# A change to a kernel

A Trainium2 kernel in raw Bass. Each change is traced through the code before it is run; then its result is given, and at the end why.

## The inputs

From the reference program:

~~~python
D_MODEL = 1024
BATCH = 1
SEQ = 512
DEPTH = 2
CHUNK = 64
NORM_EPS = 1e-6
L2_EPS = 1e-6
D_FF = 2816
MACARON_WEIGHT = 0.5
DN_HEADS = 4
DN_HEAD_DIM = 128
DN_WIDTH = DN_HEADS * DN_HEAD_DIM
CONV_K = 4
SWA_Q_HEADS = 8
SWA_KV_HEADS = 2
SWA_GROUP = SWA_Q_HEADS // SWA_KV_HEADS
SWA_HEAD_DIM = 64
SWA_Q_WIDTH = SWA_Q_HEADS * SWA_HEAD_DIM
SWA_KV_WIDTH = SWA_KV_HEADS * SWA_HEAD_DIM
SWA_WINDOW = 128
WINDOW_CHUNKS = SWA_WINDOW // CHUNK
ROPE_THETA = 10000.0
MIX_SPLIT_SIZES = (DN_WIDTH, DN_WIDTH, DN_WIDTH, DN_WIDTH, DN_HEADS, DN_HEADS,
                   SWA_Q_WIDTH, SWA_KV_WIDTH, SWA_KV_WIDTH, D_MODEL, D_MODEL)
MIX_IN_WIDTH = sum(MIX_SPLIT_SIZES)
kernel_name = "hybrid_gdn_swa_macaron_block"
_drawn_inputs = setup_inputs
def setup_inputs(seed: int = 0) -> dict:
    key = jax.random.key(seed)
    ks = jax.random.split(key, 24)
    f32 = jnp.float32
    def dense(k, fan_in, fan_out):
        return jax.random.normal(k, (DEPTH, fan_in, fan_out), f32) * fan_in ** -0.5
    def gain(k, n):
        return 1.0 + 0.02 * jax.random.normal(k, (DEPTH, n), f32)
    dt = jnp.exp(jax.random.uniform(ks[10], (DEPTH, DN_HEADS), f32, math.log(1e-3), math.log(1e-1)))
    return {
        "x": jax.random.normal(ks[0], (BATCH, SEQ, D_MODEL), f32),
        "ffn1_pre_norm": gain(ks[1], D_MODEL),
        "ffn1_w_in": dense(ks[2], D_MODEL, 2 * D_FF),
        "ffn1_w_out": dense(ks[3], D_FF, D_MODEL),
        "ffn1_post_norm": gain(ks[4], D_MODEL),
        "mix_pre_norm": gain(ks[5], D_MODEL),
        "mix_w_in": dense(ks[6], D_MODEL, MIX_IN_WIDTH),
        "dn_conv_w": jax.random.normal(ks[7], (DEPTH, CONV_K, 3 * DN_WIDTH), f32) * CONV_K ** -0.5,
        "dn_a_log": jnp.log(jax.random.uniform(ks[8], (DEPTH, DN_HEADS), f32, 1.0, 16.0)),
        "dn_dt_bias": dt + jnp.log(-jnp.expm1(-dt)),
        "dn_out_norm": gain(ks[9], DN_HEAD_DIM),
        "swa_sinks": jax.random.normal(ks[11], (DEPTH, SWA_Q_HEADS), f32),
        "w_branch_a": dense(ks[12], DN_WIDTH, D_MODEL),
        "w_branch_b": dense(ks[13], SWA_Q_WIDTH, D_MODEL),
        "mix_w_out": dense(ks[14], D_MODEL, D_MODEL),
        "mix_post_norm": gain(ks[15], D_MODEL),
        "ffn2_pre_norm": gain(ks[16], D_MODEL),
        "ffn2_w_in": dense(ks[17], D_MODEL, 2 * D_FF),
        "ffn2_w_out": dense(ks[18], D_FF, D_MODEL),
        "ffn2_post_norm": gain(ks[19], D_MODEL),
    }
def setup_inputs(seed=0):
    import zlib
    import numpy as np
    out = dict(_drawn_inputs(seed))
    spreads = {}
    factors = {'ffn1_post_norm': 2.955,
     'dn_out_norm': 8.839,
     'swa_sinks': 8.0,
     'ffn2_pre_norm': 4.145,
     'ffn2_post_norm': 16.281,
     'mix_post_norm': 3.0}
    for name, (base, spread) in spreads.items():
        noise = np.random.default_rng([zlib.crc32(name.encode()), seed]).standard_normal(out[name].shape)
        drawn = base * np.exp(spread * noise) if base else spread * noise
        out[name] = jnp.asarray(drawn.astype(out[name].dtype))
    for name, factor in factors.items():
        out[name] = (out[name] * factor).astype(out[name].dtype)
    return out
~~~

## The kernel

This version passes the check below. Parts that the changes do not touch are left out, as marked.

~~~python
import concourse.bass as bass
from concourse import mybir
from contextlib import ExitStack
DEPTH, SEQ, D, FF = 2, 512, 1024, 2816
P = 128
KT = D // P
FT = FF // P
TT = SEQ // P
CH = 64
NCH = SEQ // CH
H = 4
EPS = 1e-6
DK_SCALE = float(P) ** -0.5
SWA_SCALE = float(CH) ** -0.5
RING = 4
RAWS = 2
A_CHUNKS = (FT // 2) * (KT // 2)
B_CHUNKS = 24
M_CHUNKS = 56
LAYER_CHUNKS = 2 * (A_CHUNKS + B_CHUNKS) + M_CHUNKS
CHUNK_A = (0, A_CHUNKS + B_CHUNKS + M_CHUNKS)
CHUNK_M = A_CHUNKS + B_CHUNKS
M_UNITS = 36 * 4 + 4 * 2 + 16 * 4
LAYER_UNITS = 2 * 4 * (A_CHUNKS + B_CHUNKS) + M_UNITS
UNIT_A = (0, 4 * (A_CHUNKS + B_CHUNKS) + M_UNITS)
UNIT_M = 4 * (A_CHUNKS + B_CHUNKS)
M_TILES = 38 + 16 + 8
FFN_TILES = 2 * FT + KT
LAYER_TILES = 2 * FFN_TILES + M_TILES
TILE_A = (0, FFN_TILES + M_TILES)
TILE_M = FFN_TILES
HALVES = range(16, 20)
def ends(L, n):
    return L == DEPTH - 1 and n == 2
def out_ks(i):
    return (i,) if i < 2 else (2 * i - 2, 2 * i - 1)
def m_unit(j):
    return UNIT_M + (4 * j if j < 16 else 64 + 2 * (j - 16) if j < 20 else 72 + 4 * (j - 20))
G_PRE, G_POST = (0, 16), (8, 24)
G_MIXPRE, G_MIXPOST = 32, 40
C_CONV = 48
C_ONORM = 96
C_ALOG, C_DT, C_SINK = 97, 101, 105
C_BA = 109
NPAR = C_BA + 64
K_ID, K_ONE, K_TRI, K_STRICT, K_ROT = (P * i for i in range(5))
# ... lines 47 to 49 left out
K_LEV = K_I8 + 8
LEVELS = (4, 5)
TOP = LEVELS[-1]
K_UP, K_BLK = K_LEV + 64 * len(LEVELS), K_LEV + 64 * len(LEVELS) + 64
NCONST = K_BLK + 64
SB = 16
def mix_steps():
    s = {j: [] for j in range(M_CHUNKS)}
    s[3] = [("xnorm",), ("evac", 0), ("evac", 1), ("evac", 2), ("ba",), ("evac", 3), ("conv", 0)]
    s[4] = [("bat",), ("gprep",), ("silu", 0), ("conv", 1)]
    s[5] = [("gsum",), ("conv", 2), ("silu", 1)]
    s[6] = [("conv", 3), ("silu", 2), ("decay", 0), ("decay", 1)]
    s[7] = [("evac", 4), ("evac", 5), ("evac", 6), ("evac", 7), ("silu", 3), ("off", 0), ("off", 1), ("conv", 4)]
    s[8] = [("ktr", 0), ("ktr", 1), ("conv", 5), ("silu", 4)]
    s[9] = [("ktr", 2), ("ktr", 3), ("knorm",), ("conv", 6), ("silu", 5)]
    s[10] = [("conv", 7), ("silu", 6), ("kk", 0), ("kk", 1)]
    s[11] = [("evac", 8), ("evac", 9), ("evac", 10), ("evac", 11), ("silu", 7), ("kk", 2), ("kk", 3), ("conv", 8)]
    s[12] = [("diag",), ("conv", 9), ("silu", 8)]
    s[13] = [("conv", 10), ("silu", 9), ("lst", 0)]
    s[14] = [("conv", 11), ("silu", 10), ("lst", 1), ("solve",)]
    s[15] = [("evac", 12), ("evac", 13), ("evac", 14), ("evac", 15), ("silu", 11), ("lst", 2)]
    s[16] = [("lst", 3), ("lq",), ("rope", 0), ("rope", 1)]
    s[17] = [("rope", 2), ("rope", 3), ("vtr", 0), ("vtr", 1), ("amask",)]
    s[18] = [("qk", 0), ("qk", 1), ("inv1", 0), ("inv1", 1), ("vtr", 2)]
    s[19] = [("evac", 16), ("evac", 17), ("qk", 2), ("qk", 3), ("invp", 0, 4), ("invp", 1, 4), ("vtr", 3), ("rope", 4)]
    s[20] = [("invd", 0, 4), ("invd", 1, 4), ("vwin", 0), ("vwin", 1)]
    s[21] = [("invp", 0, 5), ("invp", 1, 5)]
    s[22] = [("invd", 0, 5), ("invd", 1, 5), ("sc", 0)]
    s[23] = [("evac", i) for i in range(18, 22)] + [("zcp",), ("vx", 0), ("vx", 1)]
    s[24] = [("zx", 0), ("zx", 1)]
    s[25] = [("wt", 0), ("wt", 1)]
    s[26] = [("wt", 2), ("wt", 3)]
    for n in range(NCH):
        if n:
            s[22 + n].append(("sc", n))
        s[23 + n].append(("pt", n))
        s[24 + n].append(("pv", n))
    for t in range(TT):
        s[25 + 3 * t].append(("sv", t))
        s[26 + 3 * t].append(("so", t))
        s[27 + 3 * t].append(("on", t))
        s[28 + 3 * t].append(("otr", t))
    for i in range(4):
        s[24 + i].append(("zsilu", i))
    for g in range(4):
        s[27 + 4 * g] = [("evac", 22 + 4 * g + i) for i in range(4)] + s[27 + 4 * g]
    s[37] += [("ybs", 0), ("ybs", 1)]
    s[38] += [("ybs", 2), ("ybs", 3)]
    s[40] += [("yas", 0)]
    s[41] += [("evac", 38 + i) for i in range(4)] + [("yas", 1)]
    s[42] += [("yas", 2)]
    for b, j in enumerate((43, 45, 47)):
# ... lines 102 to 104 left out
MIX_STEPS = mix_steps()
# ... lines 106 to 140 left out
def count_uses():
    seen, use = {b: 0 for b in (2, 3, 4, 5, 6, 7)}, {}
    for j in range(M_CHUNKS):
        for step in MIX_STEPS[j]:
            for b in banks_of(step):
                use[step, b] = seen[b]
                seen[b] += 1
    for h in range(1, 4):
        use[("lst", h), 5] = use[("lst", 0), 5]
    return use, seen
USE, USES = count_uses()
def block_cols(v, lev, odd):
    s = 1 << lev
    names = " ".join("pabcd"[:len(v.shape) - 1])
    w = v.rearrange(f"{names} (n o s) -> {names} n o s", o=2, s=s)
    return w[:, :, odd, :] if len(v.shape) == 2 else w[:, :, :, odd, :]
def half_cols(v, lev):
    return v.rearrange("p (c n s) -> p c n s", c=8, s=1 << lev)
class Signal:
    def __init__(self, handle, per, grant=0):
        self.h, self.per, self.grant = handle, per, grant
    def at(self, layer, n):
        return layer * self.per + (n + self.grant)
def trunk(nc, wstream, xT, par, consts, rope, out):
    f32, f32r = mybir.dt.float32, mybir.dt.float32r
    ALU, ACT, AX = mybir.AluOpType, mybir.ActivationFunctionType, mybir.AxisListType
    ctx = ExitStack()
    with ctx:
        kb = 1024
        base = -(-nc.sbuf_base // 32) * 32
        top = nc.sbuf_usable_end
        def at(name, shape, off, dt=f32):
            return nc.alloc_sbuf_tensor_at(name, shape, dt, offset=base + int(off))
        X_AT, HHI_AT, HLO_AT = 0, 16 * kb, 60 * kb
# ... lines 175 to 184 left out
        free = [198 * kb]
        def small(name, cols, dt=f32):
            off = free[0]
            free[0] += -(-cols // 8) * 32
            return at(name, [P, cols], off, dt)
# ... lines 190 to 202 left out
        mx, mneg, sm, es, rden = (small(n, 8) for n in ("mx", "mneg", "sm", "es", "rden"))
# ... lines 204 to 211 left out
        Z = at("Z", [P, 16, CH], 48 * kb)
        S = at("S", [P, H, P], 48 * kb)
# ... lines 214 to 222 left out
        NN = at("NN", [P, 16, P], 60 * kb)
        o = at("o", [P, TT, H, P], 60 * kb)
        Zt = at("Zt", [P, 16, CH], 68 * kb)
        kte = at("kte", [P, TT, H, P], 72 * kb)
        cv = at("cv", [P, 4, 516], 80 * kb)
        sq = at("sq", [P, NCH, 4, CH], 80 * kb)
        sk = at("sk", [P, SEQ], 88.5 * kb)
        vwin = at("vwin", [P, NCH, P], 90.5 * kb)
        sv = at("sv", [P, SEQ], 94.5 * kb)
        pexp = at("pexp", [P, 4, P], 94.5 * kb)
        pT = at("pT", [P, 4, P], 96.5 * kb)
        skz = at("skz", [P, 2, SEQ], 98.5 * kb)
        rcs = at("rcs", [P, 2, SEQ], 144 * kb)
        Cs01 = at("Cs01", [P, 16, CH], 148 * kb)
        z = at("z", [P, H, SEQ], 144 * kb)
        gates = at("gates", [P, 16, SEQ], 72 * kb)
# ... lines 239 to 243 left out
        ps = ctx.enter_context(nc.psum_tensor("ps", [P, 8 * SEQ], f32))
        def bank(b, lo=0, n=SEQ, p0=0, p1=P):
            return ps[p0:p1, b * SEQ + lo:b * SEQ + lo + n]
        x_home = nc.dram_tensor("x_home", [P, KT, SEQ], f32).ap()
        dg_home = nc.dram_tensor("dg_home", [8, 16, SB, SB], f32).ap()
        sol_home = nc.dram_tensor("sol_home", [8, 16, SB, SB], f32).ap()
        def sem(name, per, grant=0):
            return Signal(ctx.enter_context(nc.semaphore(name)), per, grant)
# ... lines 252 to 278 left out
        pool_link = sem("pool_link", POOL_LINKS)
        pe_begun, pool_begun = sem("pe_begun", 0), sem("pool_begun", 0)
        misc = {b: sem(f"misc{b}", USES[b]) for b in USES}
# ... lines 282 to 323 left out
        p_norm = sem("p_norm", 8)
# ... lines 325 to 339 left out
        ident, ones = con[:, K_ID:K_ID + P], con[:, K_ONE:K_ONE + P]
        i64 = con[:, K_I64:K_I64 + 64]
        def chunks(v):
            return v.rearrange("p (n c) -> p n c", c=CH)
        def attn_in(i):
            return sq[:, :, i, :] if i < 4 else chunks(sk[:, :])
        def many(v, n):
            return v.rearrange("p (a c) -> p a c", a=1).to_broadcast([P, n, 64])
        def pc(layer, col, n=1):
            return prm[:, bass.ds(layer * NPAR + col, n)]
        ROW = {"x0": 0, "y0": 1, "x1": 2, "y1": 3, "x2": 4, "y2": 5}
        block = ctx.enter_context(nc.Block())
        @block.sync
        def _(sp):
# ... lines 354 to 360 left out
            sp.dma_start(raw[:, 0, :], wstream[2]).then_inc(raw_ready[2].h, 16)
            def load(L, c, cols=1024, s=0):
                s = (s + 3) % RING
                sp.wait_ge(split_done.h, split_done.at(L, c + 3 - RAWS + 1))
                sp.dma_start(raw[:, s % RAWS, 0:cols], wstream[L * LAYER_CHUNKS + (c + 3)][:, 0:cols]).then_inc(raw_ready[s].h, 16)
            def ffn(L, f):
                with sp.Fori(0, FT // 2) as it:
                    for s in range(4):
                        load(L, it * 4 + (CHUNK_A[f] + s), s=s)
                for i in range(B_CHUNKS):
                    load(L, CHUNK_A[f] + A_CHUNKS + i, 512 if i + 3 in (12, 13) else 1024, s=i % RING)
# ... lines 372 to 395 left out
        def _(pe):
            pe.sem_inc(gemm_done.h, 16)
            def mm3(o, s, w, bhi, blo, first, last):
                lh, ll = whi[:, s, w * P:(w + 1) * P], wlo[:, s, w * P:(w + 1) * P]
                pe.matmul(o, lh, bhi, start=first, stop=False)
                pe.matmul(o, lh, blo, start=False, stop=False)
                return pe.matmul(o, ll, bhi, start=False, stop=last)
            def first_chunk(L, c, s, outs, u0, bank_free):
                pe.wait_ge(split_done.h, split_done.at(L, c + 1))
                for i in range(2):
                    pe.wait_ge(u_lo.h, u_lo.at(L, u0 + 2 * s + i + 1))
                    for m, o in enumerate(outs):
                        if s == 0 and i == 0:
                            pe.wait_ge(tile_read.h, tile_read.at(L, bank_free + m + 1))
                        k = 2 * s + i
                        last = mm3(o, s, i * len(outs) + m, uhi[:, k, :], ulo[:, k, :], k == 0, k == KT - 1)
                        if i:
                            last.then_inc(gemm_done.h, 1)
            def chunk(L, c, s, outs, ks, bhi, blo, k0, kn, before=None):
                pe.wait_ge(split_done.h, split_done.at(L, c + 1))
                for m, o in enumerate(outs):
                    if before is not None:
                        before(m)
                    for i, k in enumerate(ks):
                        last = mm3(o, s, i * len(outs) + m, bhi[:, k, :], blo[:, k, :], k == k0, k == kn - 1)
                    last.then_inc(gemm_done.h, 1)
            def stat(acc, o):
                for t in range(TT):
                    last = pe.matmul(o[:, t:t + 1], acc[:, t * P:(t + 1) * P], ones[:, 0:1], start=True, stop=True)
                return last
            def row(r, o):
                for t in range(TT):
                    last = pe.matmul(o[:, t * P:(t + 1) * P], r[:, t:t + 1].to_broadcast([P, P]), ident, start=True, stop=True)
                return last
            def x_stat(L, n):
                pe.wait_ge(con_in.h, 16)
                pe.wait_ge(x_added.h, x_added.at(L, 7 * n))
                stat(tmp[:, 5, :], bank(7)).then_inc(stat_done.h, 1)
            def x_row(L, n):
                pe.wait_ge(rc_done.h, rc_done.at(L, ROW[f"x{n}"] + 1))
                row(rcx, bank(7)).then_inc(row_done.h, 1)
            def y_norm(L, n):
                pe.wait_ge(y_added.h, y_added.at(L, 7 * n + 7))
                pe.wait_ge(y7_out.h, y7_out.at(L, n + 1))
                stat(tmp[:, 2, :], bank(7)).then_inc(stat_done.h, 1)
                pe.wait_ge(rc_done.h, rc_done.at(L, ROW[f"y{n}"] + 1))
                row(rc, bank(7)).then_inc(row_done.h, 1)
# ... lines 443 to 445 left out
                        def before(m, s=s):
                            if s == 0:
                                if norm and m == 0:
                                    pe.wait_ge(tile_read.h, tile_read.at(L, TILE_A[f]))
                                    x_stat(L, 2 * f)
                                if norm and m == 2:
                                    x_row(L, 2 * f)
                                if norm and m == 3:
                                    pe.wait_ge(r_ready.h, r_ready.at(L, ROW[f"x{2 * f}"] + 1))
                                elif not (norm and m == 0):
                                    pe.wait_ge(tile_read.h, tile_read.at(L, it * 4 + (TILE_A[f] - 8 + m + 1)))
# ... lines 457 to 470 left out
                        def before(m, i=i, ks=ks):
                            if i == 0:
                                pe.wait_ge(tile_read.h, tile_read.at(L, tb - 8 + 4 * grp + m + 1))
                            if m == 0 and grp == 0:
                                pe.wait_ge(h_lo.h, h_lo.at(L, f * FT + ks[-1] + 1))
                        chunk(L, 12 * grp + (CHUNK_A[f] + A_CHUNKS + i), i % RING, outs, ks, hhi, hlo, 0, FT, before)
                y_norm(L, 2 * f)
            def use(L, step, b):
                pe.wait_ge(misc_out[b].h, misc_out[b].at(L, USE[step, b]))
            def done(ins, b):
                ins.then_inc(misc[b].h, 1)
            def free_of_waits():
                pe.sem_inc(pe_begun.h, 1)
            def mixer(L):
                def got(step, b):
                    pe.wait_ge(misc_out[b].h, misc_out[b].at(L, USE[step, b] + 1))
                def half(v, a, i):
                    return v[CH * a:CH * a + CH, i, :]
                def do(step):
# ... lines 490 to 583 left out
                    elif k in ("ktr", "vtr"):
                        t, b = step[1], banks_of(step)[0]
                        use(L, step, b)
                        pe.wait_ge(silu_done.h, silu_done.at(L, 8 if k == "vtr" else 4))
                        for h in range(H):
                            src = kq[:, 0, h, t * P:(t + 1) * P] if k == "ktr" else vT[:, h, t * P:(t + 1) * P]
# ... lines 590 to 645 left out
                    elif k == "pt":
                        n = step[1]
                        w = P if n else CH
                        use(L, step, 6)
                        pe.wait_ge(p_norm.h, p_norm.at(L, n + 1))
                        free_of_waits()
                        for b4 in range(4):
                            last = pe.transpose(bank(6, b4 * P, P, 0, w), pexp[:, b4, 0:w], ident)
                        done(last, 6)
                    elif k == "pv":
                        n = step[1]
                        w = P if n else CH
                        use(L, step, 7)
                        got(("pt", n), 6)
                        free_of_waits()
                        for gg in range(2):
# ... lines 662 to 716 left out
                        def before(m, j=j, i=i, g0=g0):
                            if i == 0:
                                prev = (g0 + m - 4 if g0 <= 16 else 14 + m if g0 == 18 and m > 1 else 16 + m if g0 == 18 else g0 + m - 4)
                                pe.wait_ge(tile_read.h, tile_read.at(L, TILE_M + prev + 1 if g0 else TILE_M - 8 + m + 1))
                                if g0 == 18 and m > 1:
                                    pe.wait_ge(misc_out[m].h, misc_out[m].at(L, USES[m]))
# ... lines 723 to 726 left out
                        def before(m, grp=grp, i=i):
                            if i == 0:
                                pe.wait_ge(tile_read.h, tile_read.at(L, TILE_M + 38 + 4 * grp + m - 4 + 1))
                            if m == 0 and grp % 2 == 0:
                                pe.wait_ge(ys_lo.h, ys_lo.at(L, 4 * (grp // 2) + 2 * i + 2))
# ... lines 732 to 734 left out
                        def before(m, grp=grp, i=i):
                            if i == 0 and grp == 1:
                                pe.wait_ge(tile_read.h, tile_read.at(L, TILE_M + 50 + m + 1))
                            if i == 0 and grp == 0:
                                pe.wait_ge(misc_out[4 + m].h, misc_out[4 + m].at(L, USES[4 + m]))
                            if m == 0 and grp == 0:
                                pe.wait_ge(mg_lo.h, mg_lo.at(L, 2 * i + 2))
# ... lines 742 to 750 left out
        def _(act):
            def split(s, slot_free, cols=1024):
                act.wait_ge(raw_ready[s].h, slot_free[0])
                act.wait_ge(gemm_done.h, slot_free[1])
                act.activation(whi[:, s, 0:cols], raw[:, s % RAWS, 0:cols], ACT.Copy).then_inc(hi_done.h, 1)
            def turn(L, c4):
                return L * (LAYER_CHUNKS // RING * 16) + c4
            linked = [0]
            def link(L, ins):
                linked[0] += 1
                ins.then_inc(act_link.h, 1)
                act.wait_ge(act_link.h, act_link.at(L, linked[0]))
            def x_parts(L, n, k, gain, first=False):
                if not first:
                    act.wait_ge(x_new.h, x_new.at(L, 8 * n + k + 1))
                act.activation(uhi[:, k, :], x[:, k, :], ACT.Copy, scale=gain).then_inc(u_hi.h, 1)
                if k >= 2:
                    act.wait_ge(x_added.h, max(k - 2, 1) if first else x_added.at(L, 7 * n + max(k - 2, 1)))
                act.activation(tmp[:, k % 2, :], x[:, k, :], ACT.Square).then_inc(sq_done.h, 1)
            def y_squares(L, n, unit, ms_):
                for m in ms_:
                    r = (m + 4) % 8
                    act.wait_ge(gemm_done.h, gemm_done.at(L, unit + m % 4 + 1))
                    if r >= 2:
                        act.wait_ge(y_added.h, y_added.at(L, 7 * n + max(r - 2, 1)))
                    act.activation(tmp[:, m % 2, :], bank(m), ACT.Square).then_inc(sq_done.h, 1)
                    if m == 7:
                        act.activation(tmp[:, 3, :], bank(7), ACT.Copy).then_inc(y7_out.h, 1)
            def r_copy(L, name, scale):
                act.wait_ge(row_done.h, row_done.at(L, ROW[name] + 1))
                act.activation(rrow[:, :], bank(7), ACT.Copy, scale=scale).then_inc(r_ready.h, 1)
            def boundary(L, n, scale):
                r_copy(L, f"y{n}", scale)
                if ends(L, n):
                    return
                for k in range(KT):
                    gain = pc(L, G_MIXPRE + k) if n == 0 else pc(L, G_PRE[1] + k) if n == 1 else pc(L + 1, G_PRE[0] + k)
                    x_parts(L, n, k, gain)
            def group_out(L, f, it):
                for i in range(2):
                    act.wait_ge(tile_read.h, tile_read.at(L, it * 4 + (TILE_A[f] + 2 * i + 1)))
                    act.activation(tmp[:, 4 + i, :], tmp[:, i, :], ACT.Tanh, scale=0.5).then_inc(ff_tanh.h, 1)
                for i in range(2):
                    act.wait_ge(ff_h.h, ff_h.at(L, it * 2 + (f * FT + i + 1)))
                    act.activation(hhi[:, bass.ds(it * 2 + i, 1), :].rearrange("p a s -> p (a s)") if not isinstance(it, int)
                                   else hhi[:, 2 * it + i, :], tmp[:, 2 + i, :], ACT.Copy, scale=0.5).then_inc(h_hi.h, 1)
            def ffn(L, f):
                def slot(it, s):
                    s3 = (s + 3) % RING
                    t = (CHUNK_A[f] + s + 3) // RING
                    split(s3, (turn(L, it * 16 + 16 * (t + 1)), gemm_done.at(L, it * 16 + (UNIT_A[f] + 4 * s))))
# ... lines 802 to 822 left out
            def mixer(L):
                def ready(step, b):
                    act.wait_ge(misc[b].h, misc[b].at(L, USE[step, b] + 1))
                def do(step):
                    k = step[0]
                    if k == "xnorm":
                        act.activation(bab[:, :].rearrange("p (k c) -> p k c", c=16)[:, :, 0:8], pc(L, C_BA, 64).rearrange("p (k c) -> p k c", c=8),
                                       ACT.Copy).then_inc(ba_hi.h, 1)
                        act.activation(ealog[:, :], pc(L, C_ALOG, 4), ACT.Exp).then_inc(ea_done.h, 1)
                        r_copy(L, "x1", 1.0)
                    elif k == "conv":
# ... lines 834 to 845 left out
                    elif k == "gprep":
# ... lines 847 to 849 left out
                        for t in range(TT):
                            act.activation(beta[:, 4 * t:4 * t + 4], ba[:, 8 * t:8 * t + 4], ACT.Tanh, scale=0.5)
                        act.activation(ga_t[:, :], ga_t[:, :], ACT.Ln, bias=1.0).then_inc(g_act.h, 1)
                    elif k == "gsum":
                        ready(step, 5)
                        act.activation(exs[:, :], bank(5, 0, 48), ACT.Exp).then_inc(misc_out[5].h, 1)
                    elif k == "decay":
                        i = step[1]
# ... lines 858 to 861 left out
                        act.activation(attnT[0:CH, 8 * i:8 * i + 8, 0:CH], src[0:CH, :, :], ACT.Exp)
                        act.activation(attnT[CH:P, 8 * i:8 * i + 8, CH:P], src[CH:P, :, :], ACT.Exp).then_inc(misc_out[6 + i].h, 1)
                    elif k == "off":
                        i = step[1]
                        ready(step, 4 + i)
                        src = bank(4 + i, 0, SEQ, 0, CH).rearrange("p (a c) -> p a c", c=CH)
                        act.activation(NN[0:CH, 8 * i:8 * i + 8, CH:P], src, ACT.Exp)
                        act.activation(attnT[0:CH, 8 * i:8 * i + 8, CH:P], src, ACT.Exp).then_inc(misc_out[4 + i].h, 1)
                    elif k == "ktr":
                        t, b = step[1], banks_of(step)[0]
# ... lines 872 to 892 left out
                    elif k == "zcp":
                        for i in range(2):
                            for b in banks_of(("invd", i, TOP)):
                                act.wait_ge(misc_out[b].h, misc_out[b].at(L, USE[("invd", i, TOP), b] + 1))
                        act.wait_ge(zf_zero.h, zf_zero.at(L, 1))
                        act.activation(Zf[0:CH, :, 0:CH], Z[0:CH, :, :], ACT.Copy)
# ... lines 899 to 922 left out
                        act.activation(wneg[:, :, t * P:(t + 1) * P], bank(b).rearrange("p (h c) -> p h c", c=P), ACT.Copy,
                                       scale=-1.0).then_inc(misc_out[b].h, 1)
                    elif k == "sc":
                        n = step[1]
                        w = P if n else CH
                        act.wait_ge(sc_max.h, sc_max.at(L, n + 1))
                        if n:
                            act.wait_ge(misc[6].h, misc[6].at(L, USE[("pt", n - 1), 6] + 1))
                        act.activation(es[:, 0:4], mneg[:, 4:8], ACT.Exp).then_inc(es_done.h, 1)
                        for b4 in range(4):
                            last = act.activation(pexp[:, b4, 0:w], bank(5, b4 * P, w), ACT.Exp, bias=mneg[:, b4:b4 + 1],
                                                  scale=SWA_SCALE, accum_out=sm[:, b4:b4 + 1])
                        last.then_inc(misc_out[5].h, 1)
                    elif k == "pt":
                        n = step[1]
                        w = P if n else CH
                        ready(step, 6)
                        if n:
                            act.wait_ge(misc[7].h, misc[7].at(L, USE[("pv", n - 1), 7] + 1))
                        act.activation(pT[0:w, :, :], bank(6, 0, SEQ, 0, w).rearrange("p (a c) -> p a c", c=P),
                                       ACT.Copy).then_inc(misc_out[6].h, 1)
# ... lines 944 to 948 left out
                    elif k == "so":
                        t = step[1]
                        if t:
# ... lines 952 to 955 left out
                            last.then_inc(misc_out[7].h, 1)
                        act.wait_ge(misc_out[6].h, misc_out[6].at(L, USE[step, 6] + 1))
                        if t:
                            act.wait_ge(sso_done.h, sso_done.at(L, t))
# ... lines 960 to 973 left out
                    elif k == "ybs":
                        t = step[1]
                        if t == 0:
                            act.wait_ge(misc_out[6].h, misc_out[6].at(L, USE[("so", TT - 1), 6] + 1))
                        act.activation(ybhi[:, t, :], yb[:, t, :], ACT.Copy).then_inc(ys_hi.h, 1)
                    elif k == "yas":
                        h = step[1]
                        if h == 0:
                            act.wait_ge(misc_out[4].h, misc_out[4].at(L, USE[("otr", TT - 1), 4] + 1))
                        act.activation(yahi[:, h, :].rearrange("p (t c) -> p t c", c=P), o[:, :, h, :], ACT.Copy, scale=0.5).then_inc(ys_hi.h, 1)
                    elif k == "evac" and step[1] >= 46:
# ... lines 985 to 1012 left out
        def _(dve):
# ... lines 1014 to 1018 left out
            def link(L, ins):
                linked[0] += 1
                ins.then_inc(dve_link.h, 1)
                dve.wait_ge(dve_link.h, dve_link.at(L, linked[0]))
            def split(L, c, s, cols=1024):
                dve.wait_ge(hi_done.h, hi_done.at(L, c + 1))
                dve.tensor_tensor(wlo[:, s, 0:cols], raw[:, s % RAWS, 0:cols], whi[:, s, 0:cols].bitcast(f32), ALU.subtract) \
                   .then_inc(split_done.h, 1)
            def u_part(L, n, k, gain, first=False):
                dve.wait_ge(u_hi.h, k + 1 if first else u_hi.at(L, 8 * n + k + 1))
                dve.scalar_tensor_tensor(ulo[:, k, :], x[:, k, :], gain, uhi[:, k, :].bitcast(f32), ALU.mult, ALU.subtract) \
                   .then_inc(u_lo.h, 1)
            def y_sums(L, n, ms_):
                for m in ms_:
                    r = (m + 4) % 8
                    if r == 0:
                        continue
                    dve.wait_ge(sq_done.h, sq_done.at(L, 16 * n + r + 1))
                    if r > 1:
                        dve.wait_ge(y_added.h, y_added.at(L, 7 * n + r - 1))
                    dve.tensor_tensor(tmp[:, 2, :], tmp[:, 2 if r > 1 else 0, :], tmp[:, m % 2, :], ALU.add).then_inc(y_added.h, 1)
            def x_sum(L, n, k, first=False):
                dve.wait_ge(sq_done.h, k + 1 if first else sq_done.at(L, 16 * n + 8 + k + 1))
                if k > 1:
                    dve.wait_ge(x_added.h, k - 1 if first else x_added.at(L, 7 * n + k - 1))
                dve.tensor_tensor(tmp[:, 5, :], tmp[:, 5 if k > 1 else 0, :], tmp[:, k % 2, :], ALU.add).then_inc(x_added.h, 1)
            def mean(L, name, src, cols, scale):
                dve.wait_ge(stat_done.h, stat_done.at(L, ROW[name] + 1))
                if ROW[name]:
                    dve.wait_ge(rc_done.h, rc_done.at(L, ROW[name]))
                dve.tensor_scalar(ms[:, 0:cols], src, scale, EPS, ALU.mult, ALU.add).then_inc(ms_done.h, 1)
            def boundary(L, n):
                mean(L, f"y{n}", bank(7, 0, 4), 4, 1.0 / D)
# ... lines 1052 to 1055 left out
                def gain(k):
                    return pc(L, G_MIXPRE + k) if n == 0 else pc(L, G_PRE[1] + k) if n == 1 else pc(L + 1, G_PRE[0] + k)
# ... lines 1058 to 1097 left out
                def group(it, odd):
                    for s in range(4):
                        split(L, it * 4 + (CHUNK_A[f] + s + 3), (s + 3) % RING)
                    group_out(L, f, it, odd)
# ... lines 1102 to 1113 left out
            def mixer(L):
                def ready(step, b):
                    dve.wait_ge(misc[b].h, misc[b].at(L, USE[step, b] + 1))
                def got(step, b):
                    dve.wait_ge(misc_out[b].h, misc_out[b].at(L, USE[step, b] + 1))
                def cols(v, lo, n, w, p0=0, p1=P):
                    return v[p0:p1, lo:lo + n].rearrange("p (a c) -> p a c", c=1).to_broadcast([p1 - p0, n, w])
                def do(step):
# ... lines 1122 to 1261 left out
                    elif k == "solve":
                        dve.wait_ge(tri_in.h, tri_in.at(L, 16))
                        dve.wait_ge(sol_init.h, sol_init.at(L, 1))
                        X = sol[:, 0:SB * SB].rearrange("p (i j) -> p i j", j=SB)
# ... lines 1266 to 1291 left out
                    elif k == "ktr":
# ... lines 1293 to 1297 left out
                        dve.tensor_tensor(kte[:, t, :, :], src, cols(exs, 4 * t, 4, P), ALU.mult)
                        dve.tensor_tensor(ktl[:, t, :, :], src, cols(exs, 16 + 4 * t, 4, P), ALU.mult).then_inc(misc_out[b].h, 1)
                    elif k == "rope":
                        i, b = step[1], banks_of(step)[0]
# ... lines 1302 to 1312 left out
                    elif k == "sc":
                        n = step[1]
                        w = P if n else CH
                        ready(step, 5)
                        link(L, dve.reduce_max(mx[:, 0:4], bank(5).rearrange("p (a c) -> p a c", c=P)[:, :, 0:w], AX.X))
                        link(L, dve.scalar_tensor_tensor(mx[:, 4:8], mx[:, 0:4], SWA_SCALE, pc(L, C_SINK, 4), ALU.mult, ALU.max))
                        link(L, dve.tensor_scalar(mneg[:, 0:4], mx[:, 4:8], -1.0, None, ALU.mult))
                        dve.tensor_tensor(mneg[:, 4:8], pc(L, C_SINK, 4), mneg[:, 0:4], ALU.add).then_inc(sc_max.h, 1)
                        dve.wait_ge(es_done.h, es_done.at(L, n + 1))
                        got(step, 5)
                        link(L, dve.tensor_tensor(rden[:, 0:4], sm[:, 0:4], es[:, 0:4], ALU.add))
                        link(L, dve.reciprocal(rden[:, 4:8], rden[:, 0:4]))
                        dve.tensor_tensor(pexp[:, :, 0:w], pexp[:, :, 0:w], cols(rden, 4, 4, w), ALU.mult).then_inc(p_norm.h, 1)
                    elif k == "sv":
                        t = step[1]
                        ready(step, 4)
                        dve.wait_ge(w_done.h, w_done.at(L, 1))
                        dve.tensor_tensor(vn[:, :, :], bank(4).rearrange("p (h d) -> p h d", d=P), cols(wcol, 4 * t, 4, P), ALU.mult) \
                           .then_inc(misc_out[4].h, 1)
                    elif k == "so":
# ... lines 1333 to 1349 left out
                        else:
                            got(step, 7)
                            dve.tensor_tensor(o[:, t, :, :], src, tmp[:, 2, :].rearrange("p (h d) -> p h d", d=P), ALU.add) \
                               .then_inc(misc_out[6].h, 1)
                    elif k == "on":
                        t = step[1]
                        dve.wait_ge(sso_done.h, sso_done.at(L, t + 1))
                        dve.scalar_tensor_tensor(mo[:, 4 * t:4 * t + 4], sso[:, 4 * t:4 * t + 4], 1.0 / P, eqs[:, 4 * t:4 * t + 4],
                                                 ALU.mult, ALU.add).then_inc(mo_done.h, 1)
                    elif k == "otr":
                        t, b = step[1], 4
                        dve.wait_ge(ro_done.h, ro_done.at(L, t + 1))
                        dve.tensor_tensor(o[:, t, :, :], o[:, t, :, :], cols(ro, 4 * t, 4, P), ALU.mult).then_inc(on_done.h, 1)
                        ready(step, 4)
                        dve.wait_ge(z_done.h, z_done.at(L, 4))
                        dve.scalar_tensor_tensor(o[:, t, :, :], bank(4).rearrange("p (h d) -> p h d", d=P), pc(L, C_ONORM),
                                                 z[:, :, t * P:(t + 1) * P], ALU.mult, ALU.mult).then_inc(misc_out[4].h, 1)
                    elif k == "zsilu":
                        i = step[1]
                        dve.wait_ge(z_tanh.h, z_tanh.at(L, i + 1))
# ... lines 1370 to 1408 left out
        def _(pool):
# ... lines 1410 to 1412 left out
            linked = [0]
            def power(L, name, dst, cols):
                pool.wait_ge(ms_done.h, ms_done.at(L, ROW[name] + 1))
                pool.tensor_tensor(dst[:, 0:cols], ms[:, 0:cols], neghalf[:, 0:cols], ALU.pow).then_inc(rc_done.h, 1)
            def mixer(L):
                def do(step):
# ... lines 1419 to 1421 left out
                    elif k == "knorm":
                        pool.wait_ge(msk_done.h, msk_done.at(L, 1))
                        pool.tensor_tensor(rinv[:, :], msk[:, :], half[:, :], ALU.pow).then_inc(rinv_done.h, 1)
                        pool.wait_ge(w_done.h, w_done.at(L, 1))
                        for i in range(2):
                            pool.wait_ge(misc_out[6 + i].h, misc_out[6 + i].at(L, USE[("decay", i), 6 + i] + 1))
                            pool.wait_ge(misc_out[4 + i].h, misc_out[4 + i].at(L, USE[("off", i), 4 + i] + 1))
                        w = wcol[:, :].rearrange("p (a c) -> p a c", c=1).to_broadcast([P, 16, CH])
                        pool.tensor_tensor(NN[:, :, 0:CH], NN[:, :, 0:CH], w, ALU.mult).then_inc(pool_link.h, 1)
                        pool.wait_ge(pool_link.h, pool_link.at(L, 1))
                        pool.tensor_tensor(NN[0:CH, :, CH:P], NN[0:CH, :, CH:P], w[0:CH, :, :], ALU.mult).then_inc(n_masked.h, 1)
                    elif k == "amask":
                        for i in range(2):
                            pool.wait_ge(misc_out[6 + i].h, misc_out[6 + i].at(L, USE[("decay", i), 6 + i] + 1))
                        pool.tensor_tensor(attnT[0:CH, :, 0:CH], attnT[0:CH, :, 0:CH], many(con[:, K_TRI64:K_TRI64 + 64], 16)[0:CH, :, :],
                                           ALU.mult).then_inc(pool_link.h, 1)
                        pool.wait_ge(pool_link.h, pool_link.at(L, 3))
                        pool.tensor_tensor(attnT[CH:P, :, CH:P], attnT[CH:P, :, CH:P], many(con[:, K_TRI64:K_TRI64 + 64], 16)[CH:P, :, :],
                                           ALU.mult).then_inc(a_masked.h, 1)
                        pool.wait_ge(a_masked.h, a_masked.at(L, 1))
                    elif k == "zcp":
                        for i in range(2):
                            for b in banks_of(("invd", i, TOP)):
                                pool.wait_ge(misc_out[b].h, misc_out[b].at(L, USE[("invd", i, TOP), b] + 1))
                        pool.memset(Zf[:, :, 0:CH], 0.0).then_inc(zf_zero.h, 1)
                    elif k == "on":
# ... lines 1448 to 1450 left out
                    elif k == "diag":
                        for i in range(2):
                            s8 = slice(8 * i, 8 * i + 8)
                            for t in (2 * i, 2 * i + 1):
                                b = banks_of(("kk", t))[0]
                                pool.wait_ge(misc_out[b].h, misc_out[b].at(L, USE[("kk", t), b] + 1))
                            pool.tensor_tensor(Cs[:, s8, :], NN[:, s8, 0:CH], many(con[:, K_UP:K_UP + 64], 8), ALU.mult).then_inc(c_done.h, 1)
                        pool.memset(sol[:, :], 0.0).then_inc(pool_link.h, 1)
                        pool.wait_ge(pool_link.h, pool_link.at(L, 2))
                        pool.memset(sol[:, :].rearrange("p (i k) -> p i k", k=SB + 1)[:, :, 0:1], 1.0).then_inc(sol_init.h, 1)
                    elif k == "invp":
                        i, lev = step[1], step[2]
                        s8 = slice(8 * i, 8 * i + 8)
                        if lev == LEVELS[0]:
                            if i == 0:
                                pool.wait_ge(z1_done.h, z1_done.at(L, 2))
                        else:
                            last = ("invp", i, lev - 1)
                            b = banks_of(last)[0]
                            pool.wait_ge(misc[b].h, misc[b].at(L, USE[last, b] + 1))
                        pool.tensor_tensor(Cs[:, s8, :], NN[:, s8, 0:CH], many(con[:, K_LEV + 64 * (lev - LEVELS[0]):][:, 0:64], 8),
                                           ALU.mult).then_inc(c_done.h, 1)
                        if lev > LEVELS[0]:
                            used = ("invd", i, lev - 1)
                            pool.wait_ge(misc[banks_of(used)[1]].h, misc[banks_of(used)[1]].at(L, USE[used, banks_of(used)[1]] + 1))
                            pool.sem_inc(pool_begun.h, 1)
                        pool.memset(Pm[:, s8, :], 0.0).then_inc(p_zero.h, 1)
# ... lines 1478 to 1488 left out
                pool.dma_start(x_home, x[:, :, :]).then_inc(x_out.h, 16)
                pool.dma_start(rcs[:, :, :], rope).then_inc(rope_in.h, 16)
                pool.memset(cv[:, :, 0:3], 0.0).then_inc(pad_zero.h, 1)
                pool.memset(attnT[:, :, 0:CH], 0.0).then_inc(a_zero.h, 1)
# ... lines 1493 to 1509 left out
DVE_LINKS = 100
ACT_LINKS = 2
POOL_LINKS = 3
def constants():
# ... lines 1514 to 1536 left out
    rope = np.stack([np.tile(np.cos(ang), (4, 1)), np.tile(np.sin(ang), (4, 1))], 1)
    return c, np.ascontiguousarray(rope.astype(np.float32))
def lay_out(a):
# ... lines 1540 to 1543 left out
    for l in range(DEPTH):
        c = [l * LAYER_CHUNKS]
        def put(w, k, tiles):
            b = np.stack([w[P * kk:P * kk + P, t] for kk in k for t in tiles], 1)
            ws[c[0], :, :b.shape[1] * P] = b.reshape(P, -1)
            c[0] += 1
        def ffn(w_in, w_out):
            for g in range(FT // 2):
                tiles = [np.arange(o + P * (2 * g + i), o + P * (2 * g + i) + P) for i in range(2) for o in (0, FF)]
                for s in range(4):
                    put(w_in, (2 * s, 2 * s + 1), tiles)
            for g in range(2):
                tiles = cols(512 * (1 - g), 4)
                for i in range(12):
                    put(w_out, out_ks(i), tiles)
        def cols(o, n):
            return [np.arange(o + P * m, o + P * m + P) for m in range(n)]
        ffn(a["ffn1_w_in"][l], a["ffn1_w_out"][l])
# ... lines 1562 to 1582 left out
        conv = a["dn_conv_w"][l]
# ... lines 1584 to 1595 left out
def kernel(**inputs):
# ... lines 1597 to 1602 left out
    con, rope = constants()
# ... lines 1604 to 1606 left out
    for name, v in (("wstream", ws), ("xT", xT), ("par", par), ("con", con), ("rope", rope)):
        arrays[f"in_{name}_dram"] = v
        args.append(nc.dram_tensor(f"in_{name}_dram", v.shape, _mybir.dt.from_np(v.dtype), kind="ExternalInput").ap())
    args.append(nc.dram_tensor("out_0_dram", (P, KT, SEQ), _mybir.dt.float32, kind="ExternalOutput").ap())
    trunk(nc, *args)
    r = _run(nc, [arrays], core_ids=[0])
    got = r.results[0]["out_0_dram"]
    return _np.ascontiguousarray(got.transpose(1, 0, 2).reshape(D, SEQ).T)[None]
~~~

## The check

Each version is built for the chip and then run in the instruction-level simulator with its race detector on. The run must end, and the outputs must be finite and agree with the reference within bounds. A version can fail by a data race, a semaphore race, a deadlock, NaN or inf, wrong values, a read of memory that it has not written, or a refusal by the build. The simulator fills memory that was never written with NaN and refuses most reads of bytes that still belong to an earlier tile.

## Change 1, to the kernel above

~~~diff
--- before.py
+++ after.py
@@ -59,7 +59,7 @@
     s[4] = [("bat",), ("gprep",), ("silu", 0), ("conv", 1)]
     s[5] = [("gsum",), ("conv", 2), ("silu", 1)]
     s[6] = [("conv", 3), ("silu", 2), ("decay", 0), ("decay", 1)]
-    s[7] = [("evac", 4), ("evac", 5), ("evac", 6), ("evac", 7), ("silu", 3), ("off", 0), ("off", 1), ("conv", 4)]
+    s[7] = [("evac", 4), ("evac", 5), ("evac", 6), ("evac", 7), ("silu", 3), ("off", 0), ("off", 1), ("amask",), ("conv", 4)]
     s[8] = [("ktr", 0), ("ktr", 1), ("conv", 5), ("silu", 4)]
     s[9] = [("ktr", 2), ("ktr", 3), ("knorm",), ("conv", 6), ("silu", 5)]
     s[10] = [("conv", 7), ("silu", 6), ("kk", 0), ("kk", 1)]
@@ -69,7 +69,7 @@
     s[14] = [("conv", 11), ("silu", 10), ("lst", 1), ("solve",)]
     s[15] = [("evac", 12), ("evac", 13), ("evac", 14), ("evac", 15), ("silu", 11), ("lst", 2)]
     s[16] = [("lst", 3), ("lq",), ("rope", 0), ("rope", 1)]
-    s[17] = [("rope", 2), ("rope", 3), ("vtr", 0), ("vtr", 1), ("amask",)]
+    s[17] = [("rope", 2), ("rope", 3), ("vtr", 0), ("vtr", 1)]
     s[18] = [("qk", 0), ("qk", 1), ("inv1", 0), ("inv1", 1), ("vtr", 2)]
     s[19] = [("evac", 16), ("evac", 17), ("qk", 2), ("qk", 3), ("invp", 0, 4), ("invp", 1, 4), ("vtr", 3), ("rope", 4)]
     s[20] = [("invd", 0, 4), ("invd", 1, 4), ("vwin", 0), ("vwin", 1)]
@@ -82,13 +82,15 @@
     for n in range(NCH):
         if n:
             s[22 + n].append(("sc", n))
-        s[23 + n].append(("pt", n))
-        s[24 + n].append(("pv", n))
+        s[23 + n].insert(0, ("scn", n))
+        s[24 + n].append(("pt", n))
+        s[25 + n].append(("pv", n))
     for t in range(TT):
         s[25 + 3 * t].append(("sv", t))
         s[26 + 3 * t].append(("so", t))
         s[27 + 3 * t].append(("on", t))
-        s[28 + 3 * t].append(("otr", t))
+        s[28 + 3 * t].insert(0, ("onm", t))
+        s[29 + 3 * t].append(("otr", t))
     for i in range(4):
         s[24 + i].append(("zsilu", i))
     for g in range(4):
@@ -229,7 +231,7 @@
         sk = at("sk", [P, SEQ], 88.5 * kb)
         vwin = at("vwin", [P, NCH, P], 90.5 * kb)
         sv = at("sv", [P, SEQ], 94.5 * kb)
-        pexp = at("pexp", [P, 4, P], 94.5 * kb)
+        pexp = [at(f"pexp{i}", [P, 4, P], (94.5, 88.5)[i] * kb) for i in range(2)]
         pT = at("pT", [P, 4, P], 96.5 * kb)
         skz = at("skz", [P, 2, SEQ], 98.5 * kb)
         rcs = at("rcs", [P, 2, SEQ], 144 * kb)
@@ -650,7 +652,7 @@
                         pe.wait_ge(p_norm.h, p_norm.at(L, n + 1))
                         free_of_waits()
                         for b4 in range(4):
-                            last = pe.transpose(bank(6, b4 * P, P, 0, w), pexp[:, b4, 0:w], ident)
+                            last = pe.transpose(bank(6, b4 * P, P, 0, w), pexp[n % 2][:, b4, 0:w], ident)
                         done(last, 6)
                     elif k == "pv":
                         n = step[1]
@@ -926,11 +928,11 @@
                         n = step[1]
                         w = P if n else CH
                         act.wait_ge(sc_max.h, sc_max.at(L, n + 1))
-                        if n:
-                            act.wait_ge(misc[6].h, misc[6].at(L, USE[("pt", n - 1), 6] + 1))
+                        if n >= 2:
+                            act.wait_ge(misc[6].h, misc[6].at(L, USE[("pt", n - 2), 6] + 1))
                         act.activation(es[:, 0:4], mneg[:, 4:8], ACT.Exp).then_inc(es_done.h, 1)
                         for b4 in range(4):
-                            last = act.activation(pexp[:, b4, 0:w], bank(5, b4 * P, w), ACT.Exp, bias=mneg[:, b4:b4 + 1],
+                            last = act.activation(pexp[n % 2][:, b4, 0:w], bank(5, b4 * P, w), ACT.Exp, bias=mneg[:, b4:b4 + 1],
                                                   scale=SWA_SCALE, accum_out=sm[:, b4:b4 + 1])
                         last.then_inc(misc_out[5].h, 1)
                     elif k == "pt":
@@ -1318,11 +1320,14 @@
                         link(L, dve.scalar_tensor_tensor(mx[:, 4:8], mx[:, 0:4], SWA_SCALE, pc(L, C_SINK, 4), ALU.mult, ALU.max))
                         link(L, dve.tensor_scalar(mneg[:, 0:4], mx[:, 4:8], -1.0, None, ALU.mult))
                         dve.tensor_tensor(mneg[:, 4:8], pc(L, C_SINK, 4), mneg[:, 0:4], ALU.add).then_inc(sc_max.h, 1)
+                    elif k == "scn":
+                        n = step[1]
+                        w = P if n else CH
                         dve.wait_ge(es_done.h, es_done.at(L, n + 1))
-                        got(step, 5)
+                        got(("sc", n), 5)
                         link(L, dve.tensor_tensor(rden[:, 0:4], sm[:, 0:4], es[:, 0:4], ALU.add))
                         link(L, dve.reciprocal(rden[:, 4:8], rden[:, 0:4]))
-                        dve.tensor_tensor(pexp[:, :, 0:w], pexp[:, :, 0:w], cols(rden, 4, 4, w), ALU.mult).then_inc(p_norm.h, 1)
+                        dve.tensor_tensor(pexp[n % 2][:, :, 0:w], pexp[n % 2][:, :, 0:w], cols(rden, 4, 4, w), ALU.mult).then_inc(p_norm.h, 1)
                     elif k == "sv":
                         t = step[1]
                         ready(step, 4)
@@ -1356,10 +1361,12 @@
                         dve.wait_ge(sso_done.h, sso_done.at(L, t + 1))
                         dve.scalar_tensor_tensor(mo[:, 4 * t:4 * t + 4], sso[:, 4 * t:4 * t + 4], 1.0 / P, eqs[:, 4 * t:4 * t + 4],
                                                  ALU.mult, ALU.add).then_inc(mo_done.h, 1)
-                    elif k == "otr":
-                        t, b = step[1], 4
+                    elif k == "onm":
+                        t = step[1]
                         dve.wait_ge(ro_done.h, ro_done.at(L, t + 1))
                         dve.tensor_tensor(o[:, t, :, :], o[:, t, :, :], cols(ro, 4 * t, 4, P), ALU.mult).then_inc(on_done.h, 1)
+                    elif k == "otr":
+                        t = step[1]
                         ready(step, 4)
                         dve.wait_ge(z_done.h, z_done.at(L, 4))
                         dve.scalar_tensor_tensor(o[:, t, :, :], bank(4).rearrange("p (h d) -> p h d", d=P), pc(L, C_ONORM),
~~~

### Trace

1. The diff, hunk by hunk.
 - (a) `("amask",)` moves from `s[17]` to `s[7]`. It touches Pool, `attnT`, `pool_link`, `a_masked`.
 - (b) New step `("scn", n)` goes at the front of slot 23+n. `pt` moves to 24+n and `pv` to 25+n (banks 6, 7).
 - (c) New step `("onm", t)` goes at the front of slot 28+3t. `otr` moves to 29+3t (bank 4).
 - (d) `pexp` becomes two buffers, at 94.5 kb and 88.5 kb.
 - (e) PE `pt` reads `pexp[n % 2]`.
 - (f) ACT `sc` waits for `pt` n-2 where it waited for n-1, and writes `pexp[n % 2]`.
 - (g) DVE `sc` is split: maxima stay, normalisation becomes `scn`, with `got(("sc", n), 5)`.
 - (h) DVE `otr` is split: the scaling by `ro` becomes `onm`, still with `on_done`.

2. Hunk (a), data side. `amask` waits for `misc_out[6 + i]` of `("decay", i)`. `decay` stands in `s[6]`, and its ACT copies into the two diagonal blocks of `attnT` are what `amask` multiplies. ACT `off` in `s[7]` writes `attnT[0:CH, ..., CH:P]`, a block `amask` does not touch. The constant `K_TRI64` is not produced by any moved step. The operands are SBUF only, legal for Pool. The data is there in time.

3. Hunk (a), semaphore side. Is a count tied to the old position? The printed Pool lines with `pool_link` are:
 - `knorm`: one increment, then `pool.wait_ge(pool_link.h, pool_link.at(L, 1))`.
 - `diag`: `pool.memset(sol[:, :], 0.0).then_inc(pool_link.h, 1)`, then `pool_link.at(L, 2)`.
 - `amask`: one increment, then `pool_link.at(L, 3)`.
 `at(layer, n)` gives layer*3 + n with `POOL_LINKS = 3` and grant 0. The old order is `knorm` in `s[9]`, `diag` in `s[12]`, `amask` in `s[17]`, so the counts were 1, 2, 3 and each wait was met by its own increment.

4. The new order by hand, layer 0. `amask` in `s[7]` comes first. Its first multiply takes `pool_link` from 0 to 1. Pool then waits for `pool_link >= 3`. The missing two increments are attached to the `knorm` multiply (`s[9]`) and the `diag` memset (`s[12]`), both later on Pool's own stream. Pool cannot reach them while it waits. The Trainium skill says each engine has its own instruction stream, and that waits are met only through semaphores. No printed line on another engine increments `pool_link`.

5. Could the unseen lines give the missing counts? The total per layer is 3, and the three printed increments use all of it, so another increment per layer would break the layer 1 target in the passing code. The loop that calls Pool's `do` is left out (in `mixer`). The hard-coded 1, 2, 3 agree with the slot order of `MIX_STEPS`, and the diff does not alter the loop. A Pool order that ignored the slots is not supported by anything printed.

6. What stalls behind it: `knorm` gives `rinv_done` and `n_masked`, and `diag` gives `c_done` and `sol_init`. DVE `solve` waits at `sol_init.at(L, 1)`. That wait stays unmet, so the stop spreads to DVE and the engines that depend on it.

7. Hunk (d), space and overlap. Each buffer is 4*128*4 = 2048 bytes. `pexp[1]` covers 88.5 to 90.5 kb, exactly `sk`, and ends where `vwin` begins. `cv` ends at 80 kb + 8256 bytes, below 88.5 kb. Is `sk` still read when ACT writes `pexp[1]` at n = 1? Its last named use would be `rope` 4 in `s[19]`. ACT waits `sc_max` 2, which DVE gives in `s[23]` after that step in its FIFO, and after PE's `sc` 1. The PE operands of `sc` are in left-out lines; `skz` at 98.5 kb is the probable key operand. No fault is shown. `gates` spans 72 to 104 kb; the index of its group evacuations is left out, so its overlap stays undecided too.

8. Hunks (e) to (g), first trips. Slot 22: DVE `sc` 0 gives `sc_max` 1, ACT writes `pexp[0]`. Slot 23: DVE `scn` 0 waits `es_done` 1 and bank 5's output, scales, gives `p_norm` 1; then `sc` 1. Slot 24: `scn` 1, PE `pt` 0 (needs `p_norm` 1), then `sc` 2, whose ACT part waits for `pt` 0, earlier on PE. Middle, n = 5: `pt` 3 and `sc` 5 share slot 27, `pt` first, and `scn` 3 was in slot 26. Last: `sc` 7 in 29, `scn` 7 in 30, `pt` 7 in 31, `pv` 7 in 32. No cycle arises.

9. Are the single small buffers safe? `mneg` for n+1 is rewritten after `scn` n has waited for ACT's last `pexp` write. `sm` and `es` for n+1 are written after `sc_max`, which DVE gives after the linked read of both and the linked reciprocal. `pT`: in slot 24+n `pv` n-1 precedes `pt` n, and ACT still waits for `misc[7]` of it. These hold.

10. Hunks (c) and (h). `onm` 0 in `s[28]` follows `on` 0 in `s[27]`; `otr` 0 in `s[29]` follows it. Bank 4 order becomes `sv` 0, `sv` 1, `otr` 0, and `USE` is recomputed from the lists. `otr` 3 lands in `s[38]`, before `yas` 0 in `s[40]`, which waits on it. Whether PE's `sv` leaned on the earlier `otr` is in left-out lines. `banks_of` for the two new names is left out as well; no verdict rests on it.

11. Weighing. The attention and output splits show no printed fault; the undecided places are the reuse of `sk`, the overlap of `gates`, PE's `sv` and the unseen helpers. The moved `amask` is certain on every schedule: Pool reaches a wait for 3 with the count at 1, and the remaining increments lie behind that wait. It occurs in layer 0, before the attention pipeline begins. The forecast is a deadlock on `pool_link`.

Verdict before the run: it deadlocks (chance of passing: 3 in 100).

### Result

The version deadlocked.

~~~text
DeadlockException: Deadlock detected!
simulate(): machine quiescent with 8 timeline(s) still parked — deadlock:
  Core 0: PL waits for an instruction of its own.
  The program has branches, so an instruction said to be still to come may never run.
  Core 0: PL is stuck at I-15720 (TensorTensor, kernel.py:1446): pool_link (Sem134) is 1 and must be >= 3. PL I-15729 (TensorTensor, kernel.py:1437) would add 1, but comes 5 instructions after this wait, on the same engine; 4 more instructions would add to it.
  Core 0: PE is stuck at I-2398 (EventSemaphore, just before kernel.py:547): misc_out7 (Sem148) is 3 and must be >= 4. ACT I-10577 (Activation, kernel.py:905) would add 1, but comes 64 instructions after I-10478, where ACT is stuck; 43 more instructions would add to it.
  Core 0: ACT is stuck at I-10478 (EventSemaphore, just before kernel.py:843): tile_read (Sem107) is 68 and must be >= 69. DVE I-12867 (TensorTensor, kernel.py:1183) would add 1, but comes 7 instructions after I-12857, where DVE is stuck; 199 more instructions would add to it.
  Core 0: SP is stuck at I-263 (DMACopy, kernel.py:367): split_done (Sem105) is 86 and must be >= 87. DVE I-12864 (TensorTensor, kernel.py:1027) would add 1, but comes 5 instructions after I-12857, where DVE is stuck; 232 more instructions would add to it.
  Core 0: DVE is stuck at I-12857 (TensorTensor, kernel.py:1236): n_masked (Sem170) is 0 and must be >= 1. PL I-15731 (TensorTensor, kernel.py:1439) would add 1, but comes 6 instructions after I-1572
~~~

## Trying a fix

Step 4 found this: the stuck wait at line 1446 is `amask`, with `pool_link` at 1 against 3, and line 1437 is the `knorm` multiply behind it. The hard-coded targets need the new order: `amask` 1, `knorm` 2, `diag` 3.

~~~diff
--- before.py
+++ after.py
@@ -1436,5 +1436,5 @@
                         w = wcol[:, :].rearrange("p (a c) -> p a c", c=1).to_broadcast([P, 16, CH])
                         pool.tensor_tensor(NN[:, :, 0:CH], NN[:, :, 0:CH], w, ALU.mult).then_inc(pool_link.h, 1)
-                        pool.wait_ge(pool_link.h, pool_link.at(L, 1))
+                        pool.wait_ge(pool_link.h, pool_link.at(L, 2))
                         pool.tensor_tensor(NN[0:CH, :, CH:P], NN[0:CH, :, CH:P], w[0:CH, :, :], ALU.mult).then_inc(n_masked.h, 1)
                     elif k == "amask":
@@ -1443,5 +1443,5 @@
                         pool.tensor_tensor(attnT[0:CH, :, 0:CH], attnT[0:CH, :, 0:CH], many(con[:, K_TRI64:K_TRI64 + 64], 16)[0:CH, :, :],
                                            ALU.mult).then_inc(pool_link.h, 1)
-                        pool.wait_ge(pool_link.h, pool_link.at(L, 3))
+                        pool.wait_ge(pool_link.h, pool_link.at(L, 1))
                         pool.tensor_tensor(attnT[CH:P, :, CH:P], attnT[CH:P, :, CH:P], many(con[:, K_TRI64:K_TRI64 + 64], 16)[CH:P, :, :],
                                            ALU.mult).then_inc(a_masked.h, 1)
@@ -1464,5 +1464,5 @@
                             pool.tensor_tensor(Cs[:, s8, :], NN[:, s8, 0:CH], many(con[:, K_UP:K_UP + 64], 8), ALU.mult).then_inc(c_done.h, 1)
                         pool.memset(sol[:, :], 0.0).then_inc(pool_link.h, 1)
-                        pool.wait_ge(pool_link.h, pool_link.at(L, 2))
+                        pool.wait_ge(pool_link.h, pool_link.at(L, 3))
                         pool.memset(sol[:, :].rearrange("p (i k) -> p i k", k=SB + 1)[:, :, 0:1], 1.0).then_inc(sol_init.h, 1)
                     elif k == "invp":
~~~

Each wait now counts its own increment: 1, 2, 3 in layer 0 and 4, 5, 6 in layer 1, so `POOL_LINKS` stays 3 and the stall at `amask` ends. The run then first reaches the attention part, where `pexp[1]` over `sk`, the later `gates` and the left-out readers may hide a second fault. The printed order shows none, so a pass is the likelier outcome. Chance of passing: 77 in 100.

The patched version passed the check.

The run confirms that renumbering the three waits ends the deadlock, and that the forecast's worry about `pexp[1]`, `sk` and `gates` showed no fault in this check; the patched version was not run on a chip. The patch cures the fault, adds no order and gives up no part of the change. The three hunks were run together, so the `knorm` and `diag` numbers are not proven singly.

## Why change 1 failed

The deciding rule comes from the code's counts and from the Trainium skill's overview: each engine runs its own instruction stream, so a wait cannot be met by an increment that comes later on the same engine. In the passing kernel the slot order matched the fixed numbers.

The numbers for `knorm` and `diag` matter as well: with `amask` at 1, and these two left at 1 and 2, they could be met before their own increments, in `diag` between two memsets of overlapping `sol` bytes (by the counts, not run). A chip would be harmed too: the skill's hang debugging page lists unsatisfiable semaphore waits as a cause of hangs (not run).

The trace in hindsight. The trace's verdict was right, and for the real cause. Step 4 decided it. Step 1 is inexact in (b) and (c): in the finished lists the `evac` steps are put in front of `scn` 4 in slot 27 and of `onm` 1 in slot 31, and `onm` 0 stands before `scn` 5 in slot 28; the verdict does not rest on this. Step 2 is false in "its ACT copies into the two diagonal blocks": those are `ACT.Exp` activations. Step 6 is false in that it sends the stop to DVE through "DVE `solve` waits at `sol_init.at(L, 1)`": the message shows DVE parked earlier, at `n_masked`. Step 5 rested on the left-out Pool loop; the message bears it out, placing the `knorm` multiply behind the `amask` wait. Steps 7 and 10 left `sk`, `gates`, PE's `sv` and `banks_of` open. The patched version keeps those edits, so the check found no fault in them.

To carry over. When a step moves within a schedule whose waits use fixed positions on one shared semaphore, recount every wait on it in the new order, both for waits that can no longer be met and for waits now met before the increment they stand for.
